# A change to a kernel

A Trainium2 kernel in raw Bass. Each change is traced through the code before it is run; then its result is given, and at the end why.

## The inputs

From the reference program:

~~~python
D_MODEL = 1024
BATCH = 1
SEQ = 512
DEPTH = 2
GRID_W = 64
ROPE_THETA = 10000.0
ATTN_HEADS = 8
ATTN_KV_HEADS = 2
ATTN_HEAD_DIM = 64
ATTN_WIDTH = ATTN_HEADS * ATTN_HEAD_DIM
KV_WIDTH = ATTN_KV_HEADS * ATTN_HEAD_DIM
Q_BLOCK = 128
CONV_CH = D_MODEL - ATTN_WIDTH
CONV_WIDTH = 31
CONV_PAD = CONV_WIDTH // 2
L0_IN = ATTN_WIDTH + 2 * KV_WIDTH + 2 * CONV_CH
RET_HEADS = 4
RET_KEY_DIM = D_MODEL // RET_HEADS
RET_VAL_DIM = 2 * RET_KEY_DIM
RET_QK_WIDTH = RET_HEADS * RET_KEY_DIM
RET_V_WIDTH = RET_HEADS * RET_VAL_DIM
L1_IN = 2 * RET_QK_WIDTH + 2 * RET_V_WIDTH
RET_CHUNK = 128
FFN_HIDDEN = -(-8 * D_MODEL // (3 * 256)) * 256
DEEPNORM_ALPHA = (2 * DEPTH) ** 0.25
DEEPNORM_BETA = (8 * DEPTH) ** -0.25
LN_EPS = 1e-5
RMS_EPS = 1e-6
kernel_name = 'hybrid_attn_conv_retention_encoder'
_drawn_inputs = setup_inputs
def setup_inputs(seed: int = 0) -> dict:
    key = jax.random.key(seed)
    ks = iter(jax.random.split(key, 40))
    def normal(shape, scale):
        return jax.random.normal(next(ks), shape, jnp.float32) * scale
    def gain(n):
        return 1.0 + normal((n,), 0.02)
    base_decay = jnp.asarray(np.log(1.0 - 2.0 ** (-5.0 - np.arange(RET_HEADS))), jnp.float32)
    d = D_MODEL
    inp = {}
    inp['x'] = normal((BATCH, SEQ, d), 1.0)
    inp['l0_w_in'] = normal((d, L0_IN), d ** -0.5)
    inp['l0_q_norm_g'] = gain(ATTN_HEAD_DIM)
    inp['l0_k_norm_g'] = gain(ATTN_HEAD_DIM)
    inp['l0_dw_w'] = normal((CONV_WIDTH, CONV_CH), CONV_WIDTH ** -0.5)
    inp['l0_dw_b'] = normal((CONV_CH,), 0.02)
    inp['l0_conv_norm_g'] = gain(CONV_CH)
    inp['l0_conv_norm_b'] = normal((CONV_CH,), 0.02)
    inp['l0_w_out'] = normal((ATTN_WIDTH + CONV_CH, d), (ATTN_WIDTH + CONV_CH) ** -0.5 * DEEPNORM_BETA)
    inp['l0_ln_mix_g'] = gain(d)
    inp['l0_ln_mix_b'] = normal((d,), 0.02)
    inp['l0_ffn_w_gate'] = normal((d, FFN_HIDDEN), d ** -0.5)
    inp['l0_ffn_w_up'] = normal((d, FFN_HIDDEN), d ** -0.5)
    inp['l0_ffn_w_down'] = normal((FFN_HIDDEN, d), FFN_HIDDEN ** -0.5 * DEEPNORM_BETA)
    inp['l0_ln_ffn_g'] = gain(d)
    inp['l0_ln_ffn_b'] = normal((d,), 0.02)
    inp['l1_w_in'] = normal((d, L1_IN), d ** -0.5)
    inp['l1_log_decay_fwd'] = base_decay * (1.0 + normal((RET_HEADS,), 0.05))
    inp['l1_log_decay_bwd'] = base_decay * (1.0 + normal((RET_HEADS,), 0.05))
    inp['l1_ret_norm_g'] = gain(RET_V_WIDTH)
    inp['l1_w_out'] = normal((RET_V_WIDTH, d), RET_V_WIDTH ** -0.5 * DEEPNORM_BETA)
    inp['l1_ln_mix_g'] = gain(d)
    inp['l1_ln_mix_b'] = normal((d,), 0.02)
    inp['l1_ffn_w_gate'] = normal((d, FFN_HIDDEN), d ** -0.5)
    inp['l1_ffn_w_up'] = normal((d, FFN_HIDDEN), d ** -0.5)
    inp['l1_ffn_w_down'] = normal((FFN_HIDDEN, d), FFN_HIDDEN ** -0.5 * DEEPNORM_BETA)
    inp['l1_ln_ffn_g'] = gain(d)
    inp['l1_ln_ffn_b'] = normal((d,), 0.02)
    return inp
def setup_inputs(seed=0):
    import zlib
    import numpy as np
    out = dict(_drawn_inputs(seed))
    spreads = {}
    factors = {'l0_q_norm_g': 8.0,
     'l0_k_norm_g': 8.0,
     'l0_dw_b': 8.0,
     'l0_conv_norm_g': 8.0,
     'l0_conv_norm_b': 8.0,
     'l1_ret_norm_g': 23.91,
     'l1_ln_mix_g': 2.69,
     'l1_ln_mix_b': 2.761,
     'l1_ln_ffn_g': 7.813,
     'l1_ln_ffn_b': 8.713}
    for name, (base, spread) in spreads.items():
        noise = np.random.default_rng([zlib.crc32(name.encode()), seed]).standard_normal(out[name].shape)
        drawn = base * np.exp(spread * noise) if base else spread * noise
        out[name] = __import__('jax').numpy.asarray(drawn.astype(out[name].dtype))
    for name, factor in factors.items():
        out[name] = (out[name] * factor).astype(out[name].dtype)
    return out
~~~

## The kernel

This version passes the check below. Parts that the changes do not touch are left out, as marked.

~~~python
from contextlib import ExitStack
import numpy as np
import concourse.bass as bass
from concourse import mybir
ALU = mybir.AluOpType
ACT = mybir.ActivationFunctionType
AX = mybir.AxisListType
F32 = mybir.dt.float32
F32R = mybir.dt.float32r
P = 128
SEQ = 512
D = 1024
TT = SEQ // P
KD = D // P
N = 512
HIDDEN = 2816
NH = HIDDEN // P
CHUNK = 2048
ALPHA = 4.0 ** 0.25
LN_EPS, RMS_EPS = 1e-5, 1e-6
# ... lines 21 to 23 left out
CT = 4
TAPS = 31
PAD = TAPS // 2
RH, RK, RV = 4, 256, 512
SPAN = 2 * SEQ - P
C_GLU = (0, 5)
# ... lines 30 to 32 left out
C_FFN0 = 11
C_DOWN0 = C_FFN0 + NH
C_RET = C_DOWN0 + NH // 2
C_OUT1 = C_RET + 6 * RH
C_FFN1 = C_OUT1 + 8
# ... lines 38 to 40 left out
SIDE_A, SIDE_B = (0, 1, 4, 5), (2, 3, 6, 7)
# ... lines 42 to 44 left out
BATCH = 4
# ... lines 46 to 53 left out
def build_encoder(nc, ins, out):
    ctx = ExitStack()
    with ctx:
        top = [-(-nc.sbuf_base // 32) * 32]
        def place(name, shape, dt, at=None):
            size = 4 * int(np.prod(shape[1:]))
            offset = top[0] if at is None else at
            if at is None:
                top[0] += -(-size // 32) * 32
            return nc.alloc_sbuf_tensor_at(name, shape, dt, offset=offset)
        x_tok = place("x_tok", [P, TT, D], F32)
# ... lines 65 to 67 left out
        raw = [place(f"raw{s}", [P, CHUNK], F32) for s in range(2)]
        w_hi = [place(f"w_hi{s}", [P, CHUNK], F32R) for s in range(2)]
# ... lines 70 to 75 stand in the diff
        qk_gain = place("qk_gain", [P, 2, HD], F32)
        rope0 = place("rope0", [P, TT, 2, HD // 2], F32)
        decay = place("decay", [P, 2, RH], F32)
        ret_gain = place("ret_gain", [P, RH * RV // P], F32)
# ... lines 80 to 85 stand in the diff
        q_ms = place("q_ms", [P, TT, HEADS], F32)
        q_scale = place("q_scale", [P, TT, HEADS], F32)
# ... lines 88 to 96 left out
        KB = 1024
# ... lines 98 to 115 left out
        z_hi = place("z_hi", [P, SEQ + 2 * PAD], F32R, xt_at + 24 * KB)
        z_lo = place("z_lo", [P, SEQ + 2 * PAD], F32R, xt_at + 28 * KB)
        zpad = place("zpad", [P, CT, SEQ + 2 * PAD], F32, work + 80 * KB)
# ... lines 119 to 140 left out
        ps = ctx.enter_context(nc.psum_tensor("ps", [P, 8, N], F32))
        def f32(ap):
            return ap.bitcast(F32)
        def sem(name):
            return ctx.enter_context(nc.semaphore(name))
# ... lines 146 to 150 left out
        out_landed = sem("out_landed")
        hi_made = sem("hi_made")
        lo_made = sem("lo_made")
        seam_lo_made = sem("seam_lo_made")
# ... lines 155 to 158 left out
        stats_seen = sem("stats_seen")
# ... lines 160 to 165 stand in the diff
        resid_read = sem("resid_read")
        gate_read = sem("gate_read")
        up_read = sem("up_read")
# ... lines 169 to 171 left out
        z_made = sem("z_made")
# ... lines 173 to 179 left out
        z_hi_made = sem("z_hi_made")
        z_lo_made = sem("z_lo_made")
# ... lines 182 to 197 left out
        kT_lo_made = sem("kT_lo_made")
# ... lines 199 to 236 left out
        g_read = sem("g_read")
# ... lines 238 to 257 left out
        class Chunk:
            def __init__(self, first, turn=0, stride=2):
                self.s = first % 2
                self.first = first
                self.c = first + stride * turn
                self.nth = first // 2 + stride // 2 * turn
                self.lo = self.c + 1 - 2 * sum(first >= seam for seam in SEAMS)
        def wait_split(eng, c):
            for n, seam in enumerate(SEAMS):
                if seam <= c < seam + 2:
                    eng.wait_ge(seam_lo_made, 2 * n + c - seam + 1)
                    return
            eng.wait_ge(lo_made, Chunk(c).lo)
# ... lines 271 to 278 left out
        def make_hi(act, ch):
            act.wait_ge(raw_landed[ch.s], 16 * ch.nth + 16)
            if ch.first >= 2:
                act.wait_ge(chunk_used, ch.c - 1)
            act.activation(w_hi[ch.s][:], raw[ch.s][:], ACT.Copy).then_inc(hi_made, 1)
        def make_lo(eng, ch, made=lo_made):
            eng.wait_ge(hi_made, ch.c + 1)
            eng.tensor_tensor(w_lo[ch.s][:], raw[ch.s][:], f32(w_hi[ch.s][:]), ALU.subtract)\
               .then_inc(made, 1)
# ... lines 288 to 291 left out
        def _(sp):
# ... lines 293 to 306 left out
            def norm_params(d, name):
                sp.dma_start(ln_gb[:, 0, :], ins[f"{name}_g"].partition_broadcast(P)).then_inc(gb_landed, 16)
                sp.dma_start(ln_gb[:, 1, :], ins[f"{name}_b"].partition_broadcast(P)).then_inc(gb_landed, 16)
            def ffn_loads(layer, c_ffn, c_down):
                for i in range(2):
                    for k, w in enumerate((gate_w[layer], up_w[layer])):
                        load(sp, Chunk(c_ffn + 2 * i + k), w[:, :, i * 256:i * 256 + 256])
                with sp.Fori(2, NH // 2) as i:
                    load(sp, Chunk(c_ffn, i), gate_w[layer][:, :, bass.ds(i * 256, 256)], looped=True)
                    load(sp, Chunk(c_ffn + 1, i), up_w[layer][:, :, bass.ds(i * 256, 256)], looped=True)
                for j in range(NH // 2):
                    if j == 2:
                        sp.wait_ge(x_normed, 4 * (2 * layer + 1))
                        norm_params(2 * layer + 1, f"l{layer}_ln_ffn")
                    load(sp, Chunk(c_down + j), down_w[layer][:, 2 * j:2 * j + 2, :])
            sp.wait_ge(conv_turned, TT)
            norm_params(0, "l0_ln_mix")
            ffn_loads(0, C_FFN0, C_DOWN0)
            for c in range(2):
                load(sp, Chunk(C_RET + c), W1[:, :, D * c:D * c + 256])
            sp.wait_ge(x_normed, 4 * 2)
            sp.dma_start(rope1[:], ins["rope1"]).then_inc(rope1_landed, 16)
            for h in range(RH):
                if h:
                    for c in range(2):
                        load(sp, Chunk(C_RET + c + 6 * h), W1[:, :, D * c + RK * h:D * c + RK * h + 256])
                for c in range(4):
                    col = 2 * D + RH * RV * (c // 2) + RV * h
                    load(sp, Chunk(C_RET + 2 + c + 6 * h), W1[:, 4 * (c % 2):4 * (c % 2) + 4, col:col + RV])
            for j in range(8):
                if j == 2:
                    sp.wait_ge(rot_made, 4 * RH)
                    norm_params(2, "l1_ln_mix")
                kt, col = 4 * (j % 4), N * (j // 4)
                load(sp, Chunk(C_OUT1 + j), WO1[:, kt:kt + 4, col:col + N])
            ffn_loads(1, C_FFN1, C_DOWN1)
            for t in range(TT):
                sp.wait_ge(x_normed, 4 * 3 + t + 1)
                sp.dma_start(out[0, t * P:(t + 1) * P, :], x_tok[:, t, :]).then_inc(out_landed, 16)
            sp.wait_ge(out_landed, 16 * TT)
        @block.gpsimd
        def _(pool):
            own = [0]
            def mine(instruction):
                own[0] += 1
                instruction.then_inc(pool_own, 1)
                pool.wait_ge(pool_own, own[0])
            mine(nc.gpsimd.memset(ident[:], 0.0))
            mine(nc.gpsimd.affine_select(out=ident[:], in_=ident[:], compare_op=ALU.not_equal, fill=1.0,
                                         base=0, pattern=[[-1, P]], channel_multiplier=1))
            mine(nc.gpsimd.memset(minus_one[:], -1.0))
            nc.gpsimd.memset(minus_half[:], -0.5).then_inc(consts_made, 1)
            nc.gpsimd.memset(zpad[:], 0.0).then_inc(consts_made, 1)
# ... lines 360 to 362 left out
            for x in range(2):
                for out_half, (a, b) in enumerate(((0, 1), (1, 0))):
                    for in_half, table in enumerate((a, b)):
                        dims = slice(HD // 2 * in_half, HD // 2 * (in_half + 1))
# ... lines 367 to 375 stand in the diff
                    pool.wait_ge(part_tapped, n + 2)
                    if n:
                        pool.wait_ge(part_added, n)
                    nc.gpsimd.tensor_tensor(acc[:, 1, :], acc[:, 1, :], tap_part[:, n % 4, :], ALU.add)\
# ... lines 380 to 396 left out
            def diagonals(b):
                first, count = BATCH * b, min(BATCH, TAPS - BATCH * b)
# ... lines 399 to 424 left out
            def divide_outputs(n):
# ... lines 426 to 431 left out
                mine(nc.gpsimd.tensor_tensor(o, o_raw[n % 2][:, :, 0, :], o_raw[n % 2][:, :, 1, :], ALU.add))
                nc.gpsimd.tensor_tensor(o, o, row_inv[:, steps].unsqueeze(2).broadcast_to([P, GROUP, HD]), ALU.mult)\
                    .then_inc(o_divided, 1)
            for s in range(STEPS):
# ... lines 436 to 450 stand in the diff
            mine(nc.gpsimd.tensor_scalar(ahead[:], mask[:], 0.0, None, ALU.max))
            mine(nc.gpsimd.tensor_tensor(behind[:], ahead[:], mask[:], ALU.subtract))
            base = own[0]
            with pool.Fori(0, RH) as h:
# ... lines 455 to 459 left out
                pool.wait_ge(pool_own, base + 2 * h + 2)
                nc.gpsimd.tensor_tensor(mask[:], mask[:], mask_b[:], ALU.add).then_inc(exponent_made, 1)
                for t in range(TT):
# ... lines 463 to 471 stand in the diff
                             (qk_gain[:, 0, :], ins["l0_q_norm_g"].partition_broadcast(P)),
# ... lines 473 to 477 left out
            def xT_tile_hi(stage, t):
                for half in range(2):
                    n = 8 * stage + 2 * t + half
                    act.wait_ge(turned, n + 1)
                    nc.scalar.activation(xT_hi[:, 4 * half:4 * half + 4, t * P:(t + 1) * P],
                                         ps[:, t + 4 * half, :].rearrange("p (k c) -> p k c", c=P), ACT.Copy)\
                        .then_inc(xT_hi_made, 1)
# ... lines 485 to 490 left out
            def tap_products(count):
                ct = 1
                for k in range(tapped[0], min(tapped[0] + count, TAPS)):
                    tap = conv_par[:, ct, k:k + 1]
                    if k == 0:
                        act.wait_ge(par_landed, 16 * 6)
                        act.wait_ge(z_made, ct + 1)
                        nc.scalar.activation(acc[:, ct, :], zpad[:, ct, k:k + SEQ], ACT.Identity, scale=tap,
                                             bias=conv_par[:, ct, TAPS:TAPS + 1]).then_inc(part_tapped, 1)
# ... lines 500 to 517 left out
            def q_tile_hi(t):
                act.wait_ge(q_in_psum, t + 1)
                nc.scalar.activation(qT_hi[:, t, :, :], ps[:, SIDE_A[t], :].rearrange("p (j c) -> p j c", c=P), ACT.Copy)\
                    .then_inc(qT_hi_made, 1)
# ... lines 522 to 532 left out
            for g in range(KV):
                act.wait_ge(k_in_psum, g + 1)
                for side in range(2):
                    rows = slice(HD * side, HD * side + HD)
                    nc.scalar.activation(kT_hi[rows, g, side, :], ps[rows, K_BANKS[g], :], ACT.Copy).then_inc(kT_hi_made, 1)
            tap_products(6)
            for t in range(TT):
                act.wait_ge(part_made, PM_Q + t + 1) if t < TT - 1 else act.wait_ge(chunk_used, C_Q + 2)
                nc.scalar.activation(q_sq[:, t, :], ps[:, SIDE_A[t], :], ACT.Square).then_inc(q_sq_made, 1)
                if t == 0:
                    make_hi(act, Chunk(C_GLU[1] + 1))
            tap_products(3)
            tap_products(5)
# ... lines 546 to 557 stand in the diff
                    act.wait_ge(max_made, s + 1)
                    if s >= 3:
# ... lines 560 to 565 stand in the diff
                    if u >= 3:
                        act.wait_ge(head_done, u - 2)
                    nc.scalar.activation(probT_hi[:, u % 3, :], ps[:, TURN_BANKS[u % 2], :], ACT.Copy)\
# ... lines 569 to 589 left out
                if s >= CONV_TO_FEATURES:
                    ct = s - CONV_TO_FEATURES
                    act.wait_ge(conv_back, ct + 1)
                    nc.scalar.activation(swished[:, ct, :], ps[:, BACK_BANKS[ct], :], ACT.Silu,
                                         bias=conv_par[:, ct, TAPS + 2:TAPS + 3],
                                         scale=conv_par[:, ct, TAPS + 1:TAPS + 2]).then_inc(silu_made, 1)
                    act.wait_ge(silu_made, ct + 1)
                    nc.scalar.activation(catT_hi[:, 4 + ct, :], swished[:, ct, :], ACT.Copy).then_inc(swish_hi_made, 1)
            def copy_outputs(n):
# ... lines 599 to 601 left out
                nc.scalar.activation(o_raw[n % 2][:], ps[:, OUT_BANKS[n % 2], :].rearrange("p (h c d) -> p h c d", c=2, d=HD),
                                     ACT.Copy).then_inc(o_copied, 1)
            def output_hi(t):
                act.wait_ge(o_turned, t + 1)
                nc.scalar.activation(catT_hi[:, 0:4, t * P:(t + 1) * P], ps[:, SPARE, :].rearrange("p (j c) -> p j c", c=P),
                                     ACT.Copy).then_inc(att_hi_made, 1)
            for s in range(LAST_STEP):
# ... lines 609 to 621 stand in the diff
                with act.Fori(0, NH // 2) as i:
                    for m in range(2):
                        if m == 0:
                            act.wait_ge(part_made, pm + 2 * i + 1)
                        else:
                            make_hi(act, Chunk(c_ffn + 2, i))
                            act.wait_ge(chunk_used, c_ffn + 2 * i + 1)
                        act.wait_ge(up_read, f0 + 2 * i + m + 1)
                        nc.scalar.activation(tmp[m][:], ps[:, m, :], ACT.Silu).then_inc(gate_read, 1)
                    for m in range(2):
                        act.wait_ge(up_read, f0 + 2 * i + m + 3)
                        nc.scalar.activation(hT_hi[:, bass.ds(2 * i + m, 1), :], tmp[2 + m][:].unsqueeze(1), ACT.Copy)\
                            .then_inc(h_hi_made, 1)
                    make_hi(act, Chunk(c_ffn + 3, i))
                for j in range(NH // 2 - 2):
# ... lines 637 to 645 stand in the diff
                for x, dst in ((0, rq_hi), (1, rk_hi)):
                    for half in range(2):
                        act.wait_ge(rot_made, 4 * h + 2 * x + half + 1)
                        nc.scalar.activation(dst[:, half, :], tmp[2 + half][:], ACT.Copy).then_inc(rot_hi, 1)
# ... lines 650 to 654 left out
                for t in range(TT):
                    if t < TT - 1:
                        act.wait_ge(part_made, PM_RET + 8 * h + 2 + t + 1)
                    else:
                        act.wait_ge(chunk_used, C_RET + 6 * h + 4)
                    nc.scalar.activation(rv_hi[:, t, :], ps[:, SIDE_B[t], :], ACT.Copy).then_inc(rv_hi_made, 1)
# ... lines 661 to 667 left out
                for t in range(TT):
# ... lines 669 to 676 left out
                    nc.scalar.activation(tmp[2 + t % 2][:], ps[:, SIDE_A[t], :], ACT.Silu).then_inc(g_read, 1)
                make_hi(act, Chunk(C_RET + 7, h, 6))
            for q in range(32):
# ... lines 680 to 686 left out
                nc.scalar.activation(yT_hi[:, q % 8, :], ps[:, y_bank(q), :], ACT.Copy,
# ... lines 688 to 695 stand in the diff
                n, per_turn, turn = 0, 0, 0
                def value(self):
                    return self.n + self.per_turn * self.turn if self.per_turn else self.n
            own = Own()
            def mine(instruction, wait=True):
                instruction.then_inc(dve_own, 1)
                own.n += 1
                if wait:
                    dve.wait_ge(dve_own, own.value())
            def xT_tile_lo(stage, t):
                for half in range(2):
                    n = 8 * stage + 2 * t + half
                    dve.wait_ge(xT_hi_made, n + 1)
                    spot = (slice(None), slice(4 * half, 4 * half + 4), slice(t * P, (t + 1) * P))
                    nc.vector.tensor_tensor(xT_lo[spot], ps[:, t + 4 * half, :].rearrange("p (k c) -> p k c", c=P),
                                            f32(xT_hi[spot]), ALU.subtract).then_inc(xT_lo_made, 1)
# ... lines 712 to 755 left out
            def q_tile_lo(t):
                dve.wait_ge(qT_hi_made, t + 1)
                nc.vector.tensor_tensor(qT_lo[:, t, :, :], ps[:, SIDE_A[t], :].rearrange("p (j c) -> p j c", c=P),
                                        f32(qT_hi[:, t, :, :]), ALU.subtract).then_inc(qT_lo_made, 1)
# ... lines 760 to 772 left out
            for g in range(KV):
                for side in range(2):
                    rows = slice(HD * side, HD * side + HD)
                    dve.wait_ge(kT_hi_made, 2 * g + side + 1)
                    nc.vector.tensor_tensor(kT_lo[rows, g, side, :], ps[rows, K_BANKS[g], :], f32(kT_hi[rows, g, side, :]),
                                            ALU.subtract).then_inc(kT_lo_made, 1)
            conv(7)
            for t in range(TT):
                dve.wait_ge(q_sq_made, t + 1)
                rope_tile(t, 0, SIDE_A[t], HEADS, q_roped[:, t, :], q_roped_made)
                mine(nc.vector.tensor_reduce(q_ms[:, t, :], q_sq[:, t, :].rearrange("p (h d) -> p h d", d=HD), AX.X, ALU.add))
                nc.vector.tensor_scalar(q_ms[:, t, :], q_ms[:, t, :], HD * RMS_EPS, None, ALU.add).then_inc(q_ms_made, 1)
# ... lines 785 to 797 stand in the diff
                    if h == 0:
                        dve.wait_ge(q_scale_made, t + 1)
                    dve.wait_ge(scores_made, s + 1)
# ... lines 801 to 806 stand in the diff
                    nc.vector.tensor_tensor(probT_lo[:, u % 3, :], ps[:, TURN_BANKS[u % 2], :], f32(probT_hi[:, u % 3, :]),
                                            ALU.subtract).then_inc(probT_lo_made, 1)
# ... lines 809 to 813 left out
                if s - 1 in CONV_TO_TOKENS:
                    t = CONV_TO_TOKENS.index(s - 1)
                    dve.wait_ge(conv_rstd, t + 1)
                    nc.vector.tensor_scalar(conv_norm[:, t, :], ps[:, CONV_BANK, :], moments[:, t, 0:1], rstd[:, t:t + 1],
                                            ALU.subtract, ALU.mult).then_inc(conv_normed, 1)
# ... lines 819 to 825 left out
            def variance(t, halves, made, eps):
                for i, x in enumerate(halves):
                    mine(nc.vector.bn_stats(stats[:, t, i, :], x), wait=(i == len(halves) - 1))
                if own.per_turn:
                    dve.sem_inc(stats_seen, 1)
                mine(nc.vector.bn_aggr(moments[:, t, :], stats[:, t, 0:len(halves), :]))
                nc.vector.tensor_scalar(var_eps[:, t:t + 1], moments[:, t, 1:2], eps, None, ALU.add).then_inc(made, 1)
            def output_lo(t):
                dve.wait_ge(att_hi_made, t + 1)
                nc.vector.tensor_tensor(catT_lo[:, 0:4, t * P:(t + 1) * P], ps[:, SPARE, :].rearrange("p (j c) -> p j c", c=P),
                                        f32(catT_hi[:, 0:4, t * P:(t + 1) * P]), ALU.subtract).then_inc(att_lo_made, 1)
            for s in range(LAST_STEP):
                attention_step(s)
# ... lines 839 to 867 stand in the diff
                return wait
            def swiglu(layer, c_ffn, c_down, pm):
                h0, f0 = NH * layer, (NH + 2) * layer
                dve.sem_inc(up_read, 2)
                with dve.Fori(0, NH // 2) as i:
                    make_lo(dve, Chunk(c_ffn + 2, i))
                    for m in range(2):
                        if m == 0:
# ... lines 876 to 878 left out
                        dve.wait_ge(gate_read, f0 + 2 * i + m + 3)
                        nc.vector.tensor_tensor(tmp[2 + m][:], tmp[m][:], ps[:, SIDE_A[2 + m], :], ALU.mult)\
                            .then_inc(up_read, 1)
                        dve.wait_ge(h_hi_made, h0 + 2 * i + m + 1)
                        nc.vector.tensor_tensor(hT_lo[:, bass.ds(2 * i + m, 1), :], tmp[2 + m][:].unsqueeze(1),
                                                f32(hT_hi[:, bass.ds(2 * i + m, 1), :]), ALU.subtract)\
                            .then_inc(h_lo_made, 1)
                    make_lo(dve, Chunk(c_ffn + 3, i))
                for j in range(NH // 2 - 2):
                    make_lo(dve, Chunk(c_down + j + 2))
            layer_norm(0, sums(PM_OUT0, C_FFN0 - 1))
            swiglu(0, C_FFN0, C_DOWN0, PM_FFN0)
            layer_norm(1, sums(PM_DOWN0, C_RET - 1))
            dve.sem_inc(ret_masked, FREE)
            dve.sem_inc(o_normed, FREE)
# ... lines 894 to 896 left out
            with dve.Fori(0, RH) as h:
                own.per_turn, own.turn = 16, h
                cos, sin = rope1[:, 0, :], rope1[:, 1, :]
                for x, hi, lo in ((0, rq_hi, rq_lo), (1, rk_hi, rk_lo)):
                    make_lo(dve, Chunk(C_RET + 2 + x, h, 6))
                    dve.wait_ge(chunk_used, C_RET + 6 * h + x + 1)
                    x1, x2 = ps[:, SIDE_A[2 * x], :], ps[:, SIDE_A[2 * x + 1], :]
                    for half, op in ((0, ALU.subtract), (1, ALU.add)):
                        mine(nc.vector.tensor_tensor(tmp[0][:], (cos, sin)[half], x1, ALU.mult), wait=False)
# ... lines 906 to 944 left out
                for t in range(TT):
                    dve.wait_ge(g_read, 4 * h + t + 1 + FREE)
                    dve.wait_ge(o_normed, 4 * h + t + 1 + FREE)
                    y = y_tok[:, t, bass.ds(h * RV, RV)]
                    nc.vector.tensor_tensor(y, y, tmp[2 + t % 2][:], ALU.mult).then_inc(y_made, 1)
# ... lines 950 to 953 left out
            for q in range(32):
                kt, bank = q % 16, y_bank(q)
                dve.wait_ge(yT_hi_made, q + 1)
                nc.vector.scalar_tensor_tensor(yT_lo[:, q % 8, :], ps[:, bank, :], ret_gain[:, kt:kt + 1],
                                               f32(yT_hi[:, q % 8, :]), ALU.mult, ALU.subtract).then_inc(yT_lo_made, 1)
                if q % 4 == 3 and 7 <= q < 28:
                    make_lo(dve, Chunk(C_OUT1 + (q - 7) // 4 + 2))
# ... lines 961 to 968 stand in the diff
            layer_norm(3, sums(PM_DOWN1, N_CHUNKS - 1), turn=False)
        @block.tensor
        def _(pe):
            def product(dst, a, b, start, stop):
                nc.tensor.matmul(dst, a[0], b[0], start=start, stop=False)
                nc.tensor.matmul(dst, a[0], b[1], start=False, stop=False)
                return nc.tensor.matmul(dst, a[1], b[0], start=False, stop=stop)
            def weights(ch, k):
                return tuple(w[ch.s][:].rearrange("p (k n) -> p k n", k=k) for w in (w_hi, w_lo))
            def turn(stage, t):
                for half in range(2):
                    for k in range(4):
                        last = nc.tensor.transpose(ps[:, t + 4 * half, k * P:(k + 1) * P],
                                                   x_tok[:, t, (4 * half + k) * P:(4 * half + k + 1) * P], ident[:])
                    last.then_inc(turned, 1)
            def feature_tiles(ch, banks, bank_free, tokens=slice(0, SEQ), final=True):
                hi, lo = weights(ch, KD)
                for m in range(2):
                    bank_free(m)
                    cols = slice(m * P, (m + 1) * P)
                    for k in range(KD):
                        last = product(ps[:, banks[m], tokens], (hi[:, k, cols], lo[:, k, cols]),
# ... lines 991 to 997 stand in the diff
                        if half == 0:
                            split(j)
# ... lines 1000 to 1005 stand in the diff
                    hi, lo = weights(ch, rows)
# ... lines 1007 to 1020 left out
            def out_projection(c, n, sT, ready, stage, order, before_tiles):
                def part(ch, k, row, t):
                    hi, lo = weights(ch, 2)
# ... lines 1024 to 1045 left out
                for j, t in TAIL:
# ... lines 1047 to 1051 left out
                        last = part(Chunk(c + n - 2 + j), k, 2 * (n - 2 + j) + k, t)
                    if t == TT - 1:
# ... lines 1054 to 1062 stand in the diff
            pe.wait_ge(pool_own, 2)
            for t in range(TT):
                pe.wait_ge(x_landed[t], 16)
                turn(0, t)
            first_tiles(0, [Chunk(0), Chunk(1)], lambda j: wait_split(pe, j), lambda j, m: None)
            token_tiles([Chunk(C_KV)], SIDE_B, KD, 256, lambda t: None)
# ... lines 1069 to 1076 left out
            token_tiles([Chunk(C_Q), Chunk(C_Q + 1)], SIDE_A, 4, N, lambda t: pe.wait_ge(z_made, 2) if t == 0 else None,
                        k_transposes)
            def q_transposes(t):
                pe.wait_ge(q_roped_made, 2 * t + 2)
                for j in range(4):
                    last = nc.tensor.transpose(ps[:, SIDE_A[t], j * P:(j + 1) * P], q_roped[:, t, j * P:(j + 1) * P], ident[:])
                last.then_inc(q_in_psum, 1)
            wait_split(pe, C_GLU[1])
            feature_tiles(Chunk(C_GLU[1]), SIDE_B[0:2], lambda m: None)
# ... lines 1086 to 1094 stand in the diff
                    if s < 2:
                        pe.wait_ge(qT_lo_made, s + 1)
# ... lines 1097 to 1102 left out
                if 0 <= u < STEPS:
# ... lines 1104 to 1106 left out
                    if u == 1:
                        pe.wait_ge(z_made, 4)
# ... lines 1109 to 1178 left out
                           lambda row: pe.wait_ge(swish_lo_made, row - 3) if row >= 4 else None, 1,
                           ((0, 1), (2,), (3,)), before_tiles)
# ... lines 1181 to 1187 stand in the diff
                        pe.wait_ge(lo_made, ch.lo)
                        feature_tiles(ch, SIDE_A[2 * j:2 * j + 2], lambda m: pe.wait_ge(read, f0 + 2 * i + m + 1))
                out_projection(c_down, NH // 2, (hT_hi, hT_lo), lambda row: pe.wait_ge(h_lo_made, h0 + row + 1), stage,
# ... lines 1191 to 1202 stand in the diff
                for kt in range(TT):
# ... lines 1204 to 1208 left out
                for kt in range(TT):
# ... lines 1210 to 1215 left out
                            last.then_inc(o_made, 1)
# ... lines 1217 to 1222 stand in the diff
                elif q == 2:
                    pe.wait_ge(g_read, 4 * RH + FREE)
                if q < RH * TT and q % TT == 0:
                    pe.wait_ge(y_made, 4 * (q // TT + 1))
                if q == 20:
                    pe.wait_ge(resid_read, TT)
# ... lines 1229 to 1234 left out
            def y_part(q, t):
                ch, k, tok = Chunk(C_OUT1 + q // 4), q % 4, slice(t * P, (t + 1) * P)
                hi, lo = weights(ch, 4)
# ... lines 1238 to 1256 left out
            for j, t in TAIL:
                if t == 0:
                    wait_split(pe, C_FFN1 - 2 + j)
# ... lines 1260 to 1262 left out
                if t == TT - 1:
# ... lines 1264 to 1271 stand in the diff
    row, col = (t // GRID_W).astype(np.float32), (t % GRID_W).astype(np.float32)
# ... lines 1273 to 1306 left out
~~~

## The check

Each version is built for the chip and then run in the instruction-level simulator with its race detector on. The run must end, and the outputs must be finite and agree with the reference within bounds. A version can fail by a data race, a semaphore race, a deadlock, NaN or inf, wrong values, a read of memory that it has not written, or a refusal by the build. The simulator fills memory that was never written with NaN and refuses most reads of bytes that still belong to an earlier tile.

## Change 1, to the kernel above

~~~diff
--- before.py
+++ after.py
@@ -70,6 +70,7 @@
         w_lo = [place(f"w_lo{s}", [P, CHUNK], F32R) for s in range(2)]
         gb_at = top[0]
         ln_gb = place("ln_gb", [P, 2, D], F32)
+        tmp_at = top[0]
         tmp = [place(f"tmp{i}", [P, N], F32) for i in range(4)]
         ident = place("ident", [P, P], F32)
         conv_par = place("conv_par", [P, CT, TAPS + 3], F32)
@@ -80,6 +81,10 @@
         minus_half = place("minus_half", [P, 16], F32)
         minus_one = place("minus_one", [P, GROUP], F32)
         stats = place("stats", [P, TT, 2, 6], F32)
+        squares = place("squares", [P, D], F32, tmp_at)
+        x_sum = place("x_sum", [P, TT, 2], F32)
+        x_mean = place("x_mean", [P, TT], F32)
+        minus_mean = place("minus_mean", [P, TT], F32)
         moments = place("moments", [P, TT, 2], F32)
         var_eps = place("var_eps", [P, TT], F32)
         rstd = place("rstd", [P, TT], F32)
@@ -160,6 +165,7 @@
         turned = sem("turned")
         xT_hi_made = sem("xT_hi_made")
         xT_lo_made = sem("xT_lo_made")
+        mean_made = sem("mean_made")
         var_made = sem("var_made")
         rstd_made = sem("rstd_made")
         x_normed = sem("x_normed")
@@ -367,9 +373,6 @@
                         nc.gpsimd.tensor_tensor(rope_gain[:, :, x, out_half, dims], rope0[:, :, table, :],
                                                 qk_gain[:, x, dims].unsqueeze(1).broadcast_to([P, TT, HD // 2]), ALU.mult)\
                             .then_inc(rope_gain_made, 1)
-            def lo_at_seam(c):
-                for k in range(2):
-                    make_lo(pool, Chunk(c + k), seam_lo_made)
             added = [0]
             def add_taps(count):
                 for n in range(added[0], min(added[0] + count, TAPS - 1)):
@@ -436,15 +439,19 @@
                 attention_step(s)
             for n in (STEPS // GROUP - 2, STEPS // GROUP - 1):
                 divide_outputs(n)
-            def norm_rstd(d):
-                for t in range(TT):
-                    pool.wait_ge(var_made, 4 * d + t + 1)
-                    nc.gpsimd.tensor_tensor(rstd[:, t:t + 1], var_eps[:, t:t + 1], minus_half[:, 0:1], ALU.pow)\
-                        .then_inc(rstd_made, 1)
-            norm_rstd(0)
-            lo_at_seam(C_FFN0)
-            norm_rstd(1)
-            lo_at_seam(C_RET)
+            def norm_rstd(d, t):
+                pool.wait_ge(var_made, 4 * d + t + 1)
+                nc.gpsimd.tensor_scalar(rstd[:, t:t + 1], var_eps[:, t:t + 1], LN_EPS, -0.5, ALU.add, ALU.pow)\
+                    .then_inc(rstd_made, 1)
+            def seam(d, c):
+                norm_rstd(d, 0)
+                norm_rstd(d, 1)
+                make_lo(pool, Chunk(c), seam_lo_made)
+                norm_rstd(d, 2)
+                make_lo(pool, Chunk(c + 1), seam_lo_made)
+                norm_rstd(d, 3)
+            seam(0, C_FFN0)
+            seam(1, C_RET)
             pool.wait_ge(x_normed, 4 * 2)
             mine(nc.gpsimd.iota(mask[:], pattern=[[1, SPAN]], base=-(SEQ - P), channel_multiplier=-1,
                                 allow_small_or_imprecise_dtypes=True))
@@ -463,9 +470,9 @@
                     pool.wait_ge(o_var, 4 * h + t + 1)
                     nc.gpsimd.tensor_tensor(rstd[:, t:t + 1], var_eps[:, t:t + 1], minus_half[:, 0:1], ALU.pow)\
                         .then_inc(o_rstd, 1)
-            norm_rstd(2)
-            lo_at_seam(C_FFN1)
-            norm_rstd(3)
+            seam(2, C_FFN1)
+            for t in range(TT):
+                norm_rstd(3, t)
         @block.scalar
         def _(act):
             for dst, src in ((conv_par[:], ins["conv_par"]),
@@ -546,12 +553,13 @@
             for t in range(2):
                 q_tile_hi(t)
             tap_products(TAPS)
+            for t in range(2, TT):
+                q_tile_hi(t)
             glu_sigmoids(1)
             act.preload_act_table(ACT.Exp)
-            for t in range(2, TT):
-                q_tile_hi(t)
-            act.wait_ge(z_made, 4)
-            nc.scalar.activation(z_hi[:], zpad[:, 3, :], ACT.Copy).then_inc(z_hi_made, 1)
+            def z_tile_hi():
+                act.wait_ge(z_made, 4)
+                nc.scalar.activation(z_hi[:], zpad[:, 3, :], ACT.Copy).then_inc(z_hi_made, 1)
             def attention_step(s):
                 if s < STEPS:
                     t, h = s // HEADS, s % HEADS
@@ -560,6 +568,8 @@
                         act.wait_ge(prob_turned, s - 2)
                     nc.scalar.activation(tmp[s % 3][:], ps[:, SCORE_BANKS[s % 2], :], ACT.Exp, bias=neg_max[:, s:s + 1],
                                          scale=q_scale[:, t, h:h + 1], accum_out=row_sum[:, s:s + 1]).then_inc(exp_made, 1)
+                if s == 0:
+                    z_tile_hi()
                 u = s - 2
                 if 0 <= u < STEPS:
                     act.wait_ge(prob_turned, u + 1)
@@ -609,13 +619,22 @@
                 attention_step(s)
             copy_outputs(STEPS // GROUP - 1)
             output_hi(TT - 1)
-            def seam(stage, c):
-                for t in range(TT):
-                    xT_tile_hi(stage, t)
-                    if t == 1:
-                        make_hi(act, Chunk(c))
-                    if t == 2:
-                        make_hi(act, Chunk(c + 1))
+            def variance(d, t):
+                act.wait_ge(mean_made, 4 * d + t + 1)
+                nc.scalar.activation(squares[:], x_tok[:, t, :], ACT.Square, bias=minus_mean[:, t:t + 1], scale=D ** -0.5,
+                                     accum_out=var_eps[:, t:t + 1]).then_inc(var_made, 1)
+                act.wait_ge(var_made, 4 * d + t + 1)
+            def seam(d, c):
+                variance(d, 0)
+                variance(d, 1)
+                make_hi(act, Chunk(c))
+                xT_tile_hi(d + 1, 0)
+                variance(d, 2)
+                xT_tile_hi(d + 1, 1)
+                make_hi(act, Chunk(c + 1))
+                variance(d, 3)
+                xT_tile_hi(d + 1, 2)
+                xT_tile_hi(d + 1, 3)
             def swiglu(layer, c_ffn, c_down, pm):
                 g0, f0 = NH * layer, (NH + 2) * layer
                 act.sem_inc(gate_read, 2)
@@ -637,9 +656,9 @@
                     make_hi(act, Chunk(c_down + j + 2))
             for j in range(2):
                 make_hi(act, Chunk(C_OUT0 + 2 + j))
-            seam(1, C_FFN0)
+            seam(0, C_FFN0)
             swiglu(0, C_FFN0, C_DOWN0, PM_FFN0)
-            seam(2, C_RET)
+            seam(1, C_RET)
             act.sem_inc(g_read, FREE)
             with act.Fori(0, RH) as h:
                 make_hi(act, Chunk(C_RET + 2, h, 6))
@@ -688,8 +707,10 @@
                                      scale=ret_gain[:, kt:kt + 1]).then_inc(yT_hi_made, 1)
                 if q % 4 == 3 and 7 <= q < 28:
                     make_hi(act, Chunk(C_OUT1 + (q - 7) // 4 + 2))
-            seam(3, C_FFN1)
+            seam(2, C_FFN1)
             swiglu(1, C_FFN1, C_DOWN1, PM_FFN1)
+            for t in range(TT):
+                variance(3, t)
         @block.vector
         def _(dve):
             class Own:
@@ -785,13 +806,9 @@
                 if t == 0:
                     make_lo(dve, Chunk(C_GLU[1] + 1))
             conv(4)
-            for t in range(2):
+            for t in range(TT):
                 q_tile_lo(t)
             glu_products(1)
-            for t in range(2, TT):
-                q_tile_lo(t)
-            dve.wait_ge(z_hi_made, 1)
-            nc.vector.tensor_tensor(z_lo[:], zpad[:, 3, :], f32(z_hi[:]), ALU.subtract).then_inc(z_lo_made, 1)
             def attention_step(s):
                 if s < STEPS:
                     t, h = s // HEADS, s % HEADS
@@ -801,6 +818,9 @@
                     mine(nc.vector.tensor_reduce(row_max[:, s:s + 1], ps[:, SCORE_BANKS[s % 2], :], AX.X, ALU.max))
                     nc.vector.tensor_scalar(neg_max[:, s:s + 1], row_max[:, s:s + 1], q_scale[:, t, h:h + 1], -1.0,
                                             ALU.mult, ALU.mult).then_inc(max_made, 1)
+                if s == 1:
+                    dve.wait_ge(z_hi_made, 1)
+                    nc.vector.tensor_tensor(z_lo[:], zpad[:, 3, :], f32(z_hi[:]), ALU.subtract).then_inc(z_lo_made, 1)
                 u = s - 3
                 if 0 <= u < STEPS:
                     dve.wait_ge(probT_hi_made, u + 1)
@@ -839,29 +859,36 @@
             output_lo(TT - 1)
             for j in range(2):
                 make_lo(dve, Chunk(C_OUT0 + 2 + j))
+            def add_residual(t, half, made=None):
+                cols = slice(N * half, N * half + N)
+                added = nc.vector.scalar_tensor_tensor(x_tok[:, t, cols], x_tok[:, t, cols], ALPHA, ps[:, t + 4 * half, :],
+                                                       ALU.mult, ALU.add, accum_out=x_sum[:, t, half:half + 1])
+                if made is not None:
+                    added.then_inc(made, 1)
+                else:
+                    mine(added, wait=(half == 1))
             def layer_norm(d, tile_sums, halves=(0, 1), turn=True):
-                def first(t):
+                for t in range(TT):
                     tile_sums(t)
                     for half in halves:
-                        cols = slice(N * half, N * half + N)
-                        mine(nc.vector.scalar_tensor_tensor(x_tok[:, t, cols], x_tok[:, t, cols], ALPHA,
-                                                            ps[:, t + 4 * half, :], ALU.mult, ALU.add), wait=(half == 1))
-                    variance(t, [x_tok[:, t, 0:N], x_tok[:, t, N:D]], var_made, LN_EPS)
-                def second(t):
+                        add_residual(t, half)
+                    sums = x_sum[:, t, 0:1], x_sum[:, t, 1:2]
+                    nc.vector.tensor_scalar(minus_mean[:, t:t + 1], *sums, -D ** -1.5, ALU.add, ALU.mult).then_inc(mean_made, 1)
+                    mine(nc.vector.tensor_scalar(x_mean[:, t:t + 1], *sums, 1 / D, ALU.add, ALU.mult))
                     if t == 0:
                         dve.wait_ge(gb_landed, 32 * (d + 1))
+                    centred = ps[:, t:t + 5:4, :]
+                    mine(nc.vector.scalar_tensor_tensor(centred, x_tok[:, t, :].rearrange("p (a n) -> p a n", n=N), x_mean[:, t:t + 1],
+                                                        ln_gb[:, 0, :].rearrange("p (a n) -> p a n", n=N), ALU.subtract, ALU.mult))
+                    if turn and t >= 2:
+                        xT_tile_lo(d + 1, t - 2)
                     dve.wait_ge(rstd_made, 4 * d + t + 1)
-                    mine(nc.vector.scalar_tensor_tensor(x_tok[:, t, :], x_tok[:, t, :], moments[:, t, 0:1], ln_gb[:, 0, :],
-                                                        ALU.subtract, ALU.mult))
-                    nc.vector.scalar_tensor_tensor(x_tok[:, t, :], x_tok[:, t, :], rstd[:, t:t + 1], ln_gb[:, 1, :],
+                    nc.vector.scalar_tensor_tensor(x_tok[:, t, :].rearrange("p (a n) -> p a n", n=N), centred, rstd[:, t:t + 1],
+                                                   ln_gb[:, 1, :].rearrange("p (a n) -> p a n", n=N),
                                                    ALU.mult, ALU.add).then_inc(x_normed, 1)
-                for t in range(TT):
-                    first(t)
-                    second(t)
-                    if turn and t:
-                        xT_tile_lo(d + 1, t - 1)
                 if turn:
-                    xT_tile_lo(d + 1, TT - 1)
+                    for t in range(TT - 2, TT):
+                        xT_tile_lo(d + 1, t)
             def sums(pm, c_last):
                 def wait(t):
                     dve.wait_ge(part_made, pm + t + 1) if t < TT - 1 else dve.wait_ge(chunk_used, c_last + 1)
@@ -961,8 +988,7 @@
                 if q == 19:
                     for t in range(TT):
                         sums(PM_OUT1A, C_OUT1 + 3)(t)
-                        nc.vector.scalar_tensor_tensor(x_tok[:, t, 0:N], x_tok[:, t, 0:N], ALPHA, ps[:, t, :],
-                                                       ALU.mult, ALU.add).then_inc(resid_read, 1)
+                        add_residual(t, 0, resid_read)
             dve.wait_ge(resid_read, TT)
             layer_norm(2, sums(PM_OUT1B, C_FFN1 - 1), halves=(1,))
             swiglu(1, C_FFN1, C_DOWN1, PM_FFN1)
@@ -991,7 +1017,7 @@
                                        (xT_hi[:, k, tokens], xT_lo[:, k, tokens]), k == 0, k == KD - 1)
                     if final:
                         last.then_inc(chunk_used if m else part_made, 1)
-            def first_tiles(stage, chunks, split, bank_free):
+            def first_tiles(stage, chunks, split, bank_free, turns=lambda t: None):
                 for half in range(2):
                     pe.wait_ge(xT_lo_made, 8 * stage + 4 * half + 4)
                     for j, ch in enumerate(chunks):
@@ -1000,6 +1026,8 @@
                         feature_tiles(ch, SIDE_A[2 * j:2 * j + 2],
                                       (lambda m, j=j: bank_free(j, m)) if half == 0 else (lambda m: None),
                                       slice(half * SEQ // 2, (half + 1) * SEQ // 2), half == 1)
+                        if half == 0:
+                            turns(2 + j)
             def token_tiles(chunks, banks, rows, cols, bank_free, after_first=lambda: None):
                 for j, ch in enumerate(chunks):
                     pe.wait_ge(lo_made, ch.lo)
@@ -1054,9 +1082,12 @@
                         last.then_inc(chunk_used, 1)
                     elif j:
                         last.then_inc(part_made, 1)
-                if stage is not None:
-                    for t in range(TT):
-                        turn_when_normed(stage, t)
+                    early_turns(stage, j, t)
+            def early_turns(stage, j, t):
+                if stage is not None and (j, t) == (0, 3):
+                    turn_when_normed(stage, 0)
+                elif stage is not None and (j, t) == (1, 3):
+                    turn_when_normed(stage, 1)
             def turn_when_normed(stage, t):
                 pe.wait_ge(x_normed, 4 * (stage - 1) + t + 1)
                 turn(stage, t)
@@ -1086,9 +1117,8 @@
             for t in range(2):
                 q_transposes(t)
             wait_split(pe, C_GLU[1] + 1)
-            feature_tiles(Chunk(C_GLU[1] + 1), SIDE_B[2:4], lambda m: pe.wait_ge(kT_lo_made, 4) if m == 0 else None)
-            for t in range(2, TT):
-                q_transposes(t)
+            feature_tiles(Chunk(C_GLU[1] + 1), SIDE_B[2:4],
+                          lambda m: [q_transposes(t) for t in range(2, TT)] if m else pe.wait_ge(kT_lo_made, 4))
             def attention_step(s):
                 if s < STEPS:
                     t, h = s // HEADS, s % HEADS
@@ -1181,7 +1211,8 @@
             def swiglu(layer, c_ffn, c_down, stage):
                 h0, f0 = NH * layer, (NH + 2) * layer
                 first_tiles(2 * layer + 1, [Chunk(c_ffn), Chunk(c_ffn + 1)], lambda j: wait_split(pe, c_ffn + j),
-                            lambda j, m: pe.wait_ge((gate_read, up_read)[j], f0 + m + 1))
+                            lambda j, m: pe.wait_ge((gate_read, up_read)[j], f0 + m + 1),
+                            lambda t: turn_when_normed(2 * layer + 1, t))
                 with pe.Fori(1, NH // 2) as i:
                     for j, read in enumerate((gate_read, up_read)):
                         ch = Chunk(c_ffn + j, i)
@@ -1191,12 +1222,10 @@
                                ((2, 3), (0, 1)),
                                lambda tiles: pe.wait_ge(up_read, f0 + NH + 2) if tiles == (0, 1) else None)
             swiglu(0, C_FFN0, C_DOWN0, 2)
-            for j in range(2):
-                wait_split(pe, C_RET + j)
-            with pe.Fori(0, RH) as h:
-                chunks = [Chunk(C_RET + j, h, 6) for j in range(2)]
-                first_tiles(2, chunks, lambda j: pe.wait_ge(lo_made, chunks[j].lo),
-                            lambda j, m: pe.wait_ge(g_read, 4 * h + 2 * j + m + 1))
+            def queries_and_keys(h, split, turns=lambda t: None):
+                first_tiles(2, [Chunk(C_RET + j, h, 6) for j in range(2)], split,
+                            lambda j, m: pe.wait_ge(g_read, 4 * h + 2 * j + m + 1), turns)
+            def rest_of_head(h):
                 token_tiles([Chunk(C_RET + 2, h, 6), Chunk(C_RET + 3, h, 6)], SIDE_B, 4, N,
                             lambda t: pe.wait_ge(o_normed, 4 * h + t + 1))
                 pe.wait_ge(rot_lo, 4 * h + 4)
@@ -1217,6 +1246,11 @@
                     if kt < TT - 1:
                         last.then_inc(sT_used, 1)
                 token_tiles([Chunk(C_RET + 4, h, 6), Chunk(C_RET + 5, h, 6)], SIDE_A, 4, N, lambda t: None)
+            queries_and_keys(0, lambda j: wait_split(pe, C_RET + j), lambda t: turn_when_normed(2, t))
+            with pe.Fori(0, RH - 1) as h:
+                rest_of_head(h)
+                queries_and_keys(h + 1, lambda j: pe.wait_ge(lo_made, Chunk(C_RET + j, h + 1, 6).lo))
+            rest_of_head(RH - 1)
             def turn_y(q):
                 if q == 0:
                     pe.wait_ge(o_normed, 4 * RH + FREE)
@@ -1264,8 +1298,7 @@
                     last.then_inc(chunk_used, 1)
                 elif j:
                     last.then_inc(part_made, 1)
-            for t in range(TT):
-                turn_when_normed(3, t)
+                early_turns(3, j, t)
             swiglu(1, C_FFN1, C_DOWN1, None)
 def rope_tables():
     t = np.arange(SEQ)
~~~

### Trace

1. The hunks, in order.
- Placement: `tmp_at`; `squares` over `tmp[0]` and `tmp[1]`; new `x_sum`, `x_mean`, `minus_mean`.
- Semaphore `mean_made` is added.
- Pool: `lo_at_seam` is removed. `seam(d, c)` mixes `norm_rstd(d, t)` with two `make_lo` calls, and rstd becomes (var + eps)^-0.5 by `tensor_scalar`.
- ACT: `q_tile_hi` for tiles 2 and 3 moves before `glu_sigmoids(1)`, and the z_hi copy moves into attention step 0.
- ACT: `variance(d, t)` is new, and `seam` is rewritten.
- DVE: `q_tile_lo` is reordered and z_lo moves to step 1. `add_residual` gains `accum_out`, and `layer_norm` now keeps `centred` in PSUM banks t and t+4.
- PE: `first_tiles` gains `turns`. `early_turns` does tiles 0 and 1, while tiles 2 and 3 are turned inside `first_tiles`. The q transposes move between two feature tiles. The retention loop is peeled.

2. Space and aliasing. `squares` is 1024 fp32, 4096 bytes, and two `tmp` tiles are 2 x 2048 bytes, so the cover is exact. The new tiles take at most 96 bytes after rounding. Is `tmp` still in use when `variance(0, 0)` writes? It comes after `copy_outputs` and `output_hi(TT - 1)` on ACT and waits for `mean_made`, which depends on the projection of the finished attention output. The exp results had to be consumed for that output to exist, so this closes.

3. Arithmetic of the variance. `minus_mean` is -(s0+s1)·D^-1.5, which is -mean/32. The activation squares x/32 - mean/32 and sums over 1024 elements, giving the variance. Eps is added on Pool. `x_mean` is (s0+s1)/D. For d = 2, half 0's sum is written under `resid_read`, and DVE waits for that before `layer_norm(2, ...)`. The values agree.

4. Operands of `centred`. One input is `x_tok` in SBUF and the output is fp32 in PSUM. The second pass has one PSUM tensor input and SBUF biases. The Trainium skill, PSUM page, allows VectorE one PSUM tensor input and 4-byte writes. `mine` waits between the two passes, so the same-engine read after write is ordered. The banks are t and t+4, and their transposes wait on `x_normed`. Legal.

5. q and z moves. q tiles 2 and 3 go into `SIDE_A[2]` and `SIDE_A[3]`, banks 4 and 5, while the feature tiles use banks 6 and 7. ACT takes q tiles before the sigmoids and DVE does the same before the products, so neither waits on the second feature tile first. z_hi waits `z_made` 4 at step 0 and z_lo waits `z_hi_made` at step 1. The PE consumer lines of z_lo are left out.

6. Does the start of a seam progress, taking d = 0? ACT waits `mean_made` 1 and 2, and DVE's tile 0 supplies 1. Pool computes rstd 0 from `var_made` 1, and DVE raises `x_normed` to 1. PE turns tile 0 after `(0, 3)` of TAIL. TAIL's order is left out, and nothing is rested on it. ACT copies tile 0 to xT_hi, then does variance 2. DVE does `xT_tile_lo(1, 0)` in its t = 2 trip and `xT_tile_lo(1, 1)` in its t = 3 trip. Pool gets hi chunks c and c+1 from ACT in matching order. After this, `xT_lo_made` can reach 8+4 = 12, with tiles 2 and 3 not yet turned.

7. Who turns tiles 2 and 3? In `first_tiles`, for half 0 and j = 0, PE executes in order: the wait `xT_lo_made >= 12`, `split(0)`, `feature_tiles(...)`, then `turns(2)`. `feature_tiles` calls `bank_free(m)` before the products of each m. In `swiglu` that is `pe.wait_ge((gate_read, up_read)[j], f0 + m + 1)`. With layer 0, f0 = 0, so j = 0, m = 0 needs `gate_read >= 1`, and m = 1 needs 2.

8. Who raises `gate_read` to 1? On ACT, `swiglu` opens with `act.sem_inc(gate_read, 2)`, and the loop then adds one per silu. Could a left-out line add one earlier? The counts test this: a layer adds 2 + 2·11 = 24 = NH + 2, exactly the stride of f0. DVE's first wait is `f0 + 2 * i + m + 3` = 3, which is the two free counts plus the first silu. An extra earlier count would let DVE read `tmp[0]` before that silu. So the free counts come from that `sem_inc` alone, and `gate_read` is 0 until ACT reaches `swiglu`.

9. When does ACT reach it? The call order is `seam(0, C_FFN0)` then `swiglu(0, ...)`. The new `seam` ends with `xT_tile_hi(d + 1, 2)` and `xT_tile_hi(d + 1, 3)`. The first, with stage 1, t = 2, half 0, has n = 8 + 4 = 12 and waits `turned >= 13`. `turned` stands at 8 from stage 0 plus 4 from tiles 0 and 1 of stage 1, so 12. The next increment is PE's `turn(1, 2)`, which is `turns(2)` from step 7. The wait and the `sem_inc` sit in one ACT stream, so the increment cannot pass the wait.

10. The cycle is complete. PE stands at `gate_read >= 1` before `turns(2)`. ACT stands at `turned >= 13` before `sem_inc(gate_read, 2)`. Does the older code show why this was harmless? There, all four turns were issued at the end of `out_projection`, before the first `bank_free` wait, so ACT could finish its seam. The diff moves two of them behind that wait and leaves the free counts where they were.

11. Other places of the same form. For j = 1, PE needs `up_read >= 1` before `turns(3)`. DVE's `sem_inc(up_read, 2)` follows `layer_norm`, whose last calls `xT_tile_lo(1, 2)` and `(1, 3)` need ACT's copies of tiles 2 and 3. That is a second cycle. In retention, `queries_and_keys(0, ...)` waits `g_read >= 1` before `turns(2)`, while `act.sem_inc(g_read, FREE)` follows `seam(1, C_RET)`: a third.

12. Weighing. The peeled loop keeps its indices: heads 0 to 2 in the loop, `h + 1` for the next queries, and `RH - 1` last. The norm arithmetic, aliasing and PSUM uses traced above close. The circular wait at the first seam depends on no timing, since each engine's stream is in order and neither count has another source. The forecast is a hang at the first seam, with ACT and PE waiting on each other and DVE, Pool and SP stalling behind them.

Verdict before the run: it deadlocks (chance of passing: 4 in 100).

### Result

The version was refused by the build.

~~~text
AssertionError: tensor_scalar on nc.gpsimd: op0=add and op1=pow must each be one of bypass, add, subtract, mult, max, min, is_equal, is_gt, is_ge, is_le, is_lt, the Pool engine's TENSOR_SCALAR op set (neuron-cc: NCC_IXCG966 "Instruction engine check failed (Pool)"; a bit-vector op pair is a Vector-engine-only form there, NCC_IBIR766). not_equal and the bit-vector ops run on nc.vector.tensor_scalar; divide, pow, mod and abs_max on neither engine's tensor_scalar
  line 353, in build_encoder: @block.gpsimd
  line 453, in _: seam(0, C_FFN0)
  line 447, in seam: norm_rstd(d, 0)
  line 444, in norm_rstd: nc.gpsimd.tensor_scalar(rstd[:, t:t + 1], var_eps[:, t:t + 1], LN_EPS, -0.5, ALU.add, ALU.pow)\
~~~

## Trying a fix

The message names the Pool `tensor_scalar` in `norm_rstd`, called from `seam(0, C_FFN0)`: its op0 add is in the Pool set, its op1 pow is not. The change replaced `tensor_tensor(..., minus_half[:, 0:1], ALU.pow)`, which had built, because eps moved from the DVE variance to Pool. The repair can add `LN_EPS` and take the power in separate legal instructions, with a completion wait or an explicit drain between them. `pool_own` is not used: the retention loop counts it by `base + 2 * h + 2`, so the Python `own[0]` is likely behind after that loop. A semaphore of its own fits all four norms. The build stopped before steps 7 to 11 could be tested; the circular waits they found also need mending, by raising the free counts of `gate_read`, `up_read` and `g_read` before the norms.

~~~diff
--- before.py
+++ after.py
@@ -167,4 +167,5 @@
         xT_lo_made = sem("xT_lo_made")
         mean_made = sem("mean_made")
+        eps_added = sem("eps_added")
         var_made = sem("var_made")
         rstd_made = sem("rstd_made")
@@ -442,5 +443,8 @@
             def norm_rstd(d, t):
                 pool.wait_ge(var_made, 4 * d + t + 1)
-                nc.gpsimd.tensor_scalar(rstd[:, t:t + 1], var_eps[:, t:t + 1], LN_EPS, -0.5, ALU.add, ALU.pow)\
+                nc.gpsimd.tensor_scalar(var_eps[:, t:t + 1], var_eps[:, t:t + 1], LN_EPS, None, ALU.add)\
+                    .then_inc(eps_added, 1)
+                pool.wait_ge(eps_added, 4 * d + t + 1)
+                nc.gpsimd.tensor_tensor(rstd[:, t:t + 1], var_eps[:, t:t + 1], minus_half[:, 0:1], ALU.pow)\
                     .then_inc(rstd_made, 1)
             def seam(d, c):
@@ -638,5 +642,4 @@
             def swiglu(layer, c_ffn, c_down, pm):
                 g0, f0 = NH * layer, (NH + 2) * layer
-                act.sem_inc(gate_read, 2)
                 with act.Fori(0, NH // 2) as i:
                     for m in range(2):
@@ -657,8 +660,9 @@
             for j in range(2):
                 make_hi(act, Chunk(C_OUT0 + 2 + j))
+            act.sem_inc(gate_read, 2)
             seam(0, C_FFN0)
             swiglu(0, C_FFN0, C_DOWN0, PM_FFN0)
+            act.sem_inc(g_read, FREE)
             seam(1, C_RET)
-            act.sem_inc(g_read, FREE)
             with act.Fori(0, RH) as h:
                 make_hi(act, Chunk(C_RET + 2, h, 6))
@@ -708,4 +712,5 @@
                 if q % 4 == 3 and 7 <= q < 28:
                     make_hi(act, Chunk(C_OUT1 + (q - 7) // 4 + 2))
+            act.sem_inc(gate_read, 2)
             seam(2, C_FFN1)
             swiglu(1, C_FFN1, C_DOWN1, PM_FFN1)
@@ -896,5 +901,4 @@
             def swiglu(layer, c_ffn, c_down, pm):
                 h0, f0 = NH * layer, (NH + 2) * layer
-                dve.sem_inc(up_read, 2)
                 with dve.Fori(0, NH // 2) as i:
                     make_lo(dve, Chunk(c_ffn + 2, i))
@@ -914,4 +918,5 @@
                 for j in range(NH // 2 - 2):
                     make_lo(dve, Chunk(c_down + j + 2))
+            dve.sem_inc(up_read, 2)
             layer_norm(0, sums(PM_OUT0, C_FFN0 - 1))
             swiglu(0, C_FFN0, C_DOWN0, PM_FFN0)
@@ -991,4 +996,5 @@
                         add_residual(t, 0, resid_read)
             dve.wait_ge(resid_read, TT)
+            dve.sem_inc(up_read, 2)
             layer_norm(2, sums(PM_OUT1B, C_FFN1 - 1), halves=(1,))
             swiglu(1, C_FFN1, C_DOWN1, PM_FFN1)
~~~

Pool now issues forms that the working kernel used, and `eps_added` orders the add before the power. The early free counts keep their totals. They open banks 0, 1, 4 and 5 safely, because `first_tiles` has already waited for the `xT_lo_made` count that shows tiles 0 and 1 read. Remaining risks are one more semaphore, a race on a count raised early, a left-out wait, and another form that the build refuses. Passing is more likely than not. Chance of passing: 72 in 100.

The patched version passed the check.

The pass confirms that the whole patch builds and runs clean, though not on a chip. It cures the fault for the check and gives up only the fused Pool instruction. The forecast's "forms that the working kernel used" is too wide: the printed Pool `tensor_scalar` uses `ALU.max`, and `add` rests on the message. The remark on `own[0]` guesses at left-out lines. No run tested the moved free counts alone.

## Why change 1 failed

The deciding rule comes from the message: both ops of a Pool `tensor_scalar` must be in its listed set, and `pow`, the second op in the new `norm_rstd`, is not. Before the change DVE added eps, and Pool took the power by `tensor_tensor`, so the rule was met.

For the cycles the rule is that a free count must stand, in its engine's stream, before any wait that depends on the consumer passing it. The old kernel issued all four turns before the first `bank_free` wait.

On a chip. The build refuses this version, so no program exists and nothing reaches a chip.

The trace in hindsight. The arithmetic of step 3 holds, but the step stopped short. It says "Eps is added on Pool" and closes with "The values agree", checking the formula but never whether Pool's `tensor_scalar` takes `ALU.pow`. Step 4 tested operands only for the DVE instructions, and step 12 then let "the norm arithmetic" close. Its forecast of a hang at the first seam, and the verdict that the version deadlocks, were wrong as the result of this version: the build refused it. The printed code gave a warning: the removed line and the retention `o_rstd` line both take the power by `tensor_tensor` against `minus_half[:, 0:1]`, while the mask line uses `tensor_scalar` with `max`. That hints at the limit, though the message is what states it.

The cycle of steps 7 to 10 and the two of step 11 follow from the printed order, but no run showed them, because the build stopped first. The patched version does not have them: there the free counts of `gate_read`, `g_read` and `up_read` are raised before the seams and norms. Ranking the hang first skipped the build check that precedes any run.

To carry over. When a change moves an operation into a Pool `tensor_scalar`, alone or fused with another, check each op against the set the builder accepts for that instruction and engine before tracing waits; `pow` accepted in a Pool `tensor_tensor` does not make it legal in `tensor_scalar`.
